# A change to a kernel

A Trainium2 kernel in Tile. Each change is traced through the code before it is run; then its result is given, and at the end why.

## The inputs

From the reference program:

~~~python
D_MODEL = 1024
BATCH = 1
SEQ = 256
DEPTH = 2
N_MIXERS = 2
N_ATTN_LAYERS = (DEPTH + 1) // 2
N_SSD_LAYERS = DEPTH // 2
MEM_LEN = 256
EPS = 1e-6
DA_HEAD_DIM = 64
DA_N_HEADS = D_MODEL // (2 * DA_HEAD_DIM)
DA_QK_WIDTH = DA_N_HEADS * 2 * DA_HEAD_DIM
DA_V_WIDTH = DA_N_HEADS * 2 * DA_HEAD_DIM
DA_IN_WIDTH = 2 * DA_QK_WIDTH + DA_V_WIDTH
Q_BLOCK = 128
ROPE_THETA = 10000.0
SSD_EXPAND = 2
SSD_D_INNER = SSD_EXPAND * D_MODEL
SSD_HEAD_DIM = 64
SSD_N_HEADS = SSD_D_INNER // SSD_HEAD_DIM
SSD_N_GROUPS = 8
SSD_HEADS_PER_GROUP = SSD_N_HEADS // SSD_N_GROUPS
SSD_D_STATE = 128
SSD_CONV_WIDTH = 4
SSD_CONV_DIM = SSD_D_INNER + 2 * SSD_N_GROUPS * SSD_D_STATE
SSD_IN_WIDTH = SSD_D_INNER + SSD_CONV_DIM + SSD_N_HEADS
SSD_CHUNK = 128
XA_N_HEADS = 4
XA_HEAD_DIM = D_MODEL // XA_N_HEADS
FFN_HIDDEN = 2816
kernel_name = "hybrid_diffattn_mamba2_macaron_memxattn"
~~~

The reference program's inputs, by name, type and shape:

~~~text
x: float32 [1, 256, 1024]
mem: float32 [1, 256, 1024]
positions: int32 [1, 256]
ffn1_norm: float32 [2, 1024]
ffn1_w_gate: float32 [2, 1024, 2816]
ffn1_w_up: float32 [2, 1024, 2816]
ffn1_w_down: float32 [2, 2816, 1024]
mix_norm: float32 [2, 1024]
da_w_in: float32 [1, 1024, 3072]
da_lambda_q1: float32 [1, 64]
da_lambda_k1: float32 [1, 64]
da_lambda_q2: float32 [1, 64]
da_lambda_k2: float32 [1, 64]
da_subln: float32 [1, 128]
da_w_out: float32 [1, 1024, 1024]
ssd_w_in: float32 [1, 1024, 6176]
ssd_conv_w: float32 [1, 4, 4096]
ssd_conv_b: float32 [1, 4096]
ssd_dt_bias: float32 [1, 32]
ssd_A_log: float32 [1, 32]
ssd_D: float32 [1, 32]
ssd_gnorm: float32 [1, 2048]
ssd_w_out: float32 [1, 2048, 1024]
xa_norm: float32 [2, 1024]
xa_mem_norm: float32 [2, 1024]
xa_w_q: float32 [2, 1024, 1024]
xa_w_kv: float32 [2, 1024, 2048]
xa_w_o: float32 [2, 1024, 1024]
ffn2_norm: float32 [2, 1024]
ffn2_w_gate: float32 [2, 1024, 2816]
ffn2_w_up: float32 [2, 1024, 2816]
ffn2_w_down: float32 [2, 2816, 1024]
final_norm: float32 [1024]
~~~

## The kernel

This version passes the check below. Parts that the changes do not touch are left out, as marked.

~~~python
from contextlib import ExitStack
import concourse.bass as bass
import concourse.tile as tile
from concourse import mybir
from concourse._compat import with_exitstack
F32 = mybir.dt.float32
F32R = mybir.dt.float32r
BF16 = mybir.dt.bfloat16
I32 = mybir.dt.int32
AF = mybir.ActivationFunctionType
ALU = mybir.AluOpType
AX = mybir.AxisListType
P = 128
S = 256
# ... lines 15 to 18 left out
EPS = 1e-6
AHEAD = 2
T = dict(gate=5.5, hid=3.0, turn=1.3, row=5.0, rot=5.5, probs=(1.0, 4.0, 7.0, 10.0), tp=8.5, heads=4.5, otp=6.5,
         xprobs=5.0, xtp=5.5, xo=3.0, evac=1.5)
TWO_PI = 6.283185307179586
C_ID, C_TRIU, C_MASK, C_INV, C_W = 0, 128, 256, 384, 416
# ... lines 25 to 30 left out
def _pieces(step):
# ... lines 32 to 36 left out
    for _ in range(3):
        c = Fraction(_b12(float(t)))
        out.append(float(c / Fraction(step)))
# ... lines 40 to 42 left out
def trunk(ctx, tc, a, out):
    nc = tc.nc
    const = ctx.enter_context(tc.tile_pool(name="const", bufs=1))
# ... lines 46 to 50 left out
    sm = ctx.enter_context(tc.tile_pool(name="sm", bufs=3))
# ... lines 52 to 59 left out
    def work(name, n=512, dt=F32):
        return wk.tile([P, n], dt, name=name, tag="v" if n <= 256 else "w")
    ident = const.tile([P, P], F32, name="ident")
    nc.scalar.dma_start(ident, a["cst"][:, C_ID:C_ID + P])
    rows0 = const.tile([KT + 1, P], F32, name="rows0")
    nc.scalar.dma_start(rows0, a["rows0"])
    h = [[const.tile([P, 512], F32, name=f"h{t}{c}") for c in range(2)] for t in range(2)]
# ... lines 67 to 72 left out
    cst = const.tile([P, C_W - P], F32, name="cst")
    triu = cst[:, C_TRIU - P:C_TRIU]
    neghalf = const.tile([P, 16], F32, name="neghalf")
    nc.gpsimd.memset(neghalf, -0.5)
    class Pipe:
# ... lines 78 to 80 left out
        def after(self, us, f):
            self.q.append((self.t + us, f))
# ... lines 83 to 89 left out
        def when(self, us, cond, f):
            self.after(us, lambda: f() if cond() else self.when(0.6, cond, f))
# ... lines 92 to 100 left out
    pipe = Pipe()
    units = []
    written = []
    class W:
        def __init__(self, src, k0, nk, c0, n):
            self.src, self.k0, self.nk, self.c0, self.n = src, k0, nk, c0, n
            self.t = None
        def load(self, k=None, nk=None):
# ... lines 109 to 116 left out
            nc.sync.dma_start(self.t[:, k:k + nk, :], self.src[r0:r0 + nk * P, self.c0:self.c0 + self.n]
                              .rearrange("(k p) c -> p k c", p=P))
    class Gran:
        def __init__(self, k0, nk, *parts, eng=None):
            self.k0, self.nk, self.parts, self.eng = k0, nk, parts, eng or nc.vector
            self.hi = None
        def split(self):
# ... lines 124 to 130 left out
            for w, c0, n in self.parts:
                w.load()
                src = w.t[:, self.k0 - w.k0:self.k0 - w.k0 + self.nk, c0:c0 + n]
                hv = self.hi[:, :, o:o + n]
                nc.scalar.copy(hv, src)
                self.eng.tensor_tensor(self.lo[:, :, o:o + n], src, hv.bitcast(F32), op=ALU.subtract)
# ... lines 137 to 143 left out
    def use(gr):
        for g in gr:
            ready(g.at + AHEAD + 1)
            yield g
    def run_units():
        for gs, _ in units:
            for g in gs:
                g.at = len(grans)
                grans.append(g)
# ... lines 153 to 168 left out
    def proj(kind, src, c0, ncol, norm, name, fins, eng=None):
        nk = 2048 // ncol
        ws = [W(src, k, nk, c0, ncol) for k in range(0, KT, nk)]
        for i, fin in enumerate(fins):
            def run(*gr, fin=fin):
                ps = v2(acc(name))
                for g in use(gr):
                    for k in range(g.nk):
                        kt = g.k0 + k
                        xh, xl = pipe.need(norm.x, kt)
                        for j in range(2):
                            js = slice(j * P, (j + 1) * P)
                            flags = (kt == 0 and j == 0, kt == KT - 1 and j == 1)
                            if kind == "a":
                                mm3(ps[:, j, :], g.hi[:, k, js], g.lo[:, k, js], xh, xl, *flags)
                            else:
                                mm3(ps[:, j, :], xh[:, js], xl[:, js], g.hi[:, k, :], g.lo[:, k, :], *flags)
                        pipe.pe(0.72)
                fin(ps)
            units.append(([Gran(k, 4, (ws[k // nk], 256 * i, 256), eng=eng if k and not i else None) for k in (0, 4)], run))
    def wide(parts, norm, name, fin, eng=None, single=False):
        ws = [[W(src, k, 4, c0, n) for k in range(0, KT, 4)] for src, c0, n in parts]
        def run(*gr):
            ps = [acc(name) for _ in range(2)]
            for g in use(gr):
                for k in range(g.nk):
                    kt = g.k0 + k
                    xh, xl = pipe.need(norm.x, kt)
                    if single and kt < 4:
                        for i, (l, r) in enumerate(((xh, g.hi), (xl, g.hi), (xh, g.lo))):
                            for t in range(2):
                                nc.tensor.matmul(ps[t], lhsT=l[:, t * P:(t + 1) * P], rhs=r[:, k, :],
                                                 start=kt == 0 and i == 0, stop=False)
                        pipe.pe(1.36)
                        continue
                    for t in range(2):
                        ts = slice(t * P, (t + 1) * P)
                        mm3(ps[t], xh[:, ts], xl[:, ts], g.hi[:, k, :], g.lo[:, k, :], kt == 0, kt == KT - 1)
                        pipe.pe(0.68)
            fin(ps)
        cut = [(k, 1) for k in range(KT)] if single else ((0, 2), (2, 2), (4, 2), (6, 2))
        units.append(([Gran(k, nk, *((w[k // 4], 0, n) for w, (_, _, n) in zip(ws, parts)),
                            eng=eng if k in ((3, 5) if single else (6,)) else None) for k, nk in cut], run))
    def out_b(src, nkt, lhs, fin, both=False):
        banks = [[], []]
        def run(*gr, half):
            if not banks[half]:
                banks[half] += [acc("out") for _ in range(2)]
            for g in use(gr):
                for k in range(g.nk):
                    kt = g.k0 + k
                    for t in range(2):
                        xh, xl = pipe.need(lhs, kt)
                        ts = slice(t * P, (t + 1) * P)
                        mm3(banks[half][t], xh[:, ts], xl[:, ts], g.hi[:, k, :], g.lo[:, k, :], kt == 0, kt == nkt - 1)
                        pipe.pe(0.68)
                    if kt == nkt - 1:
                        fin(half, banks[half])
        ks = range(0, nkt, 4)
        for half, k0 in ([(c, k) for k in ks for c in range(2)] if both else [(c, k) for c in range(2) for k in ks]):
            nk = min(4, nkt - k0)
            w = W(src, k0, nk, half * 512, 512)
            for k in range(k0, k0 + nk, 2):
                units.append(([Gran(k, 2, (w, 0, 512))], lambda *gr, half=half: run(*gr, half=half)))
    def split_act(dst_hi, dst_lo, src, scale):
        if not isinstance(src, (list, tuple)):
            dst_hi, dst_lo, src, scale = [dst_hi], [dst_lo], [src], [scale]
        for h_, s_, c_ in zip(dst_hi, src, scale):
# ... lines 237 to 245 stand in the diff
    class Norm:
        def __init__(self, gcol, first=False):
            self.g = gcol
            self.first = first
            self.src = h
            self.x = []
            self.ss = sm.tile([P, 16], F32, name="nss", tag="nss")
            self.n = 0
        def square(self, c):
            for t in range(2):
                junk = work("sq")
                nc.scalar.activation(junk, h[t][c], AF.Square, accum_out=self.ss[:, 2 * c + t:2 * c + t + 1])
            self.n += 1
            if self.n == 2:
                s = sm.tile([P, 16], F32, name="nsum", tag="nsum")
                nc.vector.tensor_tensor(s[:, 0:2], self.ss[:, 0:2], self.ss[:, 2:4], op=ALU.add)
                self.col = rpow(s[:, 0:2], 1.0 / D, 2, "rcol")
                if self.first:
                    pipe.after(1.5, self.scaled)
        def scaled(self):
            self.src = [[slot("hn") for _ in range(2)] for _ in range(2)]
            for c in range(2):
                for t in range(2):
                    nc.scalar.activation(self.src[t][c], h[t][c], AF.Copy, scale=self.col[:, t:t + 1])
                pipe.after(1.5 + 1.5 * c, lambda c=c: self.turn(c))
        def flip(self, c, i):
            ps = v2(small_ps("xt"))
            for j in range(2):
                f = (2 * i + j) * P
                for t in range(2):
                    nc.tensor.transpose(ps[:, j, t * P:(t + 1) * P], self.src[t][c][:, f:f + P], ident)
            return ps
        def put(self, k, *pss):
            x = [tuple(xp.tile([P, S], F32R, name=n, tag=n) for n in ("xh", "xl")) for _ in pss]
            split_act([xh for xh, _ in x], [xl for _, xl in x], pss, [self.g[:, k + j:k + j + 1] for j in range(len(pss))])
            self.x += x
        def turn(self, c):
            for i in range(2):
                ps = self.flip(c, i)
                self.put(4 * c + 2 * i, ps[:, 0, :], ps[:, 1, :])
        def add(self, c):
# ... lines 287 to 291 left out
    def v2(t, j=2):
        return t.rearrange("p (j t) -> p j t", j=j)
    def upd(scale, norm):
        def fin(c, ps):
            for t in range(2):
                if scale == 1.0:
                    nc.vector.tensor_tensor(h[t][c], ps[t], h[t][c], op=ALU.add)
                else:
                    nc.vector.scalar_tensor_tensor(h[t][c], ps[t], scale, h[t][c], op0=ALU.mult, op1=ALU.add)
            norm.add(c)
        return fin
    cols0 = const.tile([P, KT + 1], F32, name="cols0")
    def begin(norm):
        nc.scalar.activation(lam, neghalf[:, 0:4], AF.Silu)
# ... lines 306 to 319 left out
        for i in range(2):
            ps = norm.flip(0, i)
            for j in range(2):
                k = 2 * i + j
                norm.put(k, ps[:, j, :])
# ... lines 325 to 327 left out
        def second():
            a = [norm.flip(1, i) for i in range(2)]
            for k in (4, 5, 6, 7):
                norm.put(k, a[k // 2 - 2][:, k % 2, :])
# ... lines 332 to 334 left out
        pipe.after(9.5, lambda: [norm.square(c) for c in range(2)])
        pipe.after(8.0, load_params)
    first_norm = nrm = Norm(cols0)
    pos_i = const.tile([P, 2], I32, name="pos")
    rows12 = slot("rows12")[:, :2 * P].rearrange("p (i c) -> p i c", i=2)
    rowpos = {nm: r for nm, r, _ in _rows()}
    vec = const.tile([P, 96], F32, name="vec")
    dtb, alog, dsk = vec[:, 0:32], vec[:, 32:64], vec[:, 64:96]
# ... lines 343 to 346 left out
    memt = [const.tile([P, S], F32, name=f"mem{j}") for j in range(KT)]
    mcol = const.tile([P, 16], F32, name="mcol")
    mnat = [[None, None], [None, None]]
    cols1 = const.tile([P, P], F32, name="cols1")
    cols2 = const.tile([P, P], F32, name="cols2")
    cossin = const.tile([P, 4, 32], F32, name="cossin")
    cos, sin = cossin[:, 0:2, :], cossin[:, 2:4, :]
    lam = const.tile([P, 4], F32, name="lam")
    mask_bf = const.tile([P, 3 * P], BF16, name="mask_bf")
    id_bf = const.tile([P, P], BF16, name="id_bf")
# ... lines 357 to 365 left out
    def param_cols():
        for src, dst in ((rows12[:, 0, :], cols1), (rows12[:, 1, :], cols2)):
            ps = small_ps("pcol")
            nc.tensor.transpose(ps[:, :P], src, ident)
            nc.vector.tensor_copy(dst, ps[:, :P])
# ... lines 371 to 381 left out
    def mem_prep():
        mss = sm.tile([P, 16], F32, name="mss", tag="mss", bufs=1)
        for t in range(2):
            for c in range(2):
                junk = work("junkm", 512)
                nc.scalar.activation(junk, mnat[t][c], AF.Square, accum_out=mss[:, 2 * c + t:2 * c + t + 1])
        nc.vector.tensor_tensor(mss[:, 4:6], mss[:, 0:2], mss[:, 2:4], op=ALU.add)
        nc.vector.tensor_scalar(mcol[:, 2:4], mss[:, 4:6], 1.0 / D, EPS, op0=ALU.mult, op1=ALU.add)
        nc.gpsimd.tensor_tensor(mcol[:, 0:2], mcol[:, 2:4], neghalf[:, 0:2], op=ALU.pow)
        for t in range(2):
            for c in range(2):
                nc.scalar.activation(mnat[t][c], mnat[t][c], AF.Copy, scale=mcol[:, t:t + 1])
        def turn(j):
# ... lines 395 to 397 left out
            nc.scalar.copy(memt[j], ps[:, :S])
        for j in range(KT):
            pipe.after(6.0 + 1.0 * j, lambda j=j: turn(j))
    def lam_col():
        pr = work("lampr", 128).rearrange("p (c d) -> p c d", c=2)
        l4 = lqk.rearrange("p (c t) d -> p c t d", t=2)
        tc.keep_in_program_order(nc.vector.tensor_tensor(pr, l4[:, :, 0, :], l4[:, :, 1, :], op=ALU.mult))
        nc.vector.tensor_reduce(lam[:, 0:2], pr, axis=AX.X, op=ALU.add)
# ... lines 406 to 409 left out
    def rope_tables():
        def work(name, n):
            return sm.tile([P, 64], F32, name=name, tag=name, bufs=2)
        ang = work("ang", S)
# ... lines 414 to 419 left out
        tot = work("tot", S)
        rest = ang
        first = True
        for step in (2.0 ** 19, 2.0 ** 7, 2.0 ** -5):
            big = 1.5 * 2.0 ** 23 * step
            part = work("part", S)
            v.tensor_scalar(part, rest, big, big, op0=ALU.add, op1=ALU.subtract)
            nr = work("nrest", S)
# ... lines 428 to 430 left out
            f = work("frac", S)
            k = work("whole", S)
            v.tensor_scalar(f, part, c1, None, op0=ALU.mult)
            v.tensor_scalar(k, f, 12582912.0, 12582912.0, op0=ALU.add, op1=ALU.subtract)
            v.tensor_tensor(f, f, k, op=ALU.subtract)
            v.scalar_tensor_tensor(f, part, c2, f, op0=ALU.mult, op1=ALU.add)
            if first:
                v.scalar_tensor_tensor(tot, part, c3, f, op0=ALU.mult, op1=ALU.add)
                first = False
            else:
                v.scalar_tensor_tensor(f, part, c3, f, op0=ALU.mult, op1=ALU.add)
                v.tensor_tensor(tot, tot, f, op=ALU.add)
        v.scalar_tensor_tensor(tot, rest, 1.0 / TWO_PI, tot, op0=ALU.mult, op1=ALU.add)
        k = work("whole2", S)
        v.tensor_scalar(k, tot, 12582912.0, 12582912.0, op0=ALU.add, op1=ALU.subtract)
        v.tensor_tensor(tot, tot, k, op=ALU.subtract)
        neg = work("neg", S)
        v.scalar_tensor_tensor(neg, tot, -1.0, tot, op0=ALU.mult, op1=ALU.max)
        v.tensor_scalar(neg, neg, -1.0, 0.25, op0=ALU.mult, op1=ALU.add)
        v.tensor_scalar(tot, tot, TWO_PI, 3.1415925, op0=ALU.mult, op1=ALU.min)
        v.tensor_scalar(tot, tot, -3.1415925, None, op0=ALU.max)
        nc.scalar.activation(cos.rearrange("p t f -> p (t f)"), neg, AF.Sin, scale=TWO_PI)
        nc.scalar.activation(sin.rearrange("p t f -> p (t f)"), tot, AF.Sin)
    def ffn_hidden(nm, l, norm, extra=None):
        hid = []
        box = {}
        def gated(c, ps, n):
            def run():
                box[c] = [work("gs") for _ in range(2)]
                for t in range(2):
                    nc.scalar.activation(box[c][t][:, :n], ps[t][:, :n], AF.Silu, scale=norm.col[:, t:t + 1])
# ... lines 462 to 469 left out
        def up_fin(c, o=0, n=512):
            def fin(ps):
# ... lines 472 to 474 left out
                for t in range(2):
                    nc.vector.scalar_tensor_tensor(us[t][:, :n], ps[t][:, o:o + n], norm.col[:, t:t + 1], us[t][:, :n],
# ... lines 477 to 482 left out
        def turn(us, n):
            for i in range(0, n // P, 2):
                tp = v2(small_ps("htp"))
# ... lines 486 to 488 left out
                hi = v2(slot("hid_hi", F32R))
                lo = v2(slot("hid_lo", F32R))
                nc.scalar.copy(hi, tp)
                nc.vector.tensor_tensor(lo, tp, hi.bitcast(F32), op=ALU.subtract)
                for j in range(2):
                    hid.append((hi[:, j, :], lo[:, j, :]))
        wg, wu = a[nm + "_w_gate"][l], a[nm + "_w_up"][l]
        first = {} if units else dict(single=True, eng=nc.gpsimd)
        for c in range(HID // 512):
            wide([(wg, c * 512, 512)], norm, "gate", gate_fin(c), **first)
            first = {}
            wide([(wu, c * 512, 512)], norm, "up", up_fin(c))
        c = HID // 512
        wide([(wg, c * 512, 256), (wu, c * 512, 256)], norm, "gateup", up_fin(c, 256, 256))
        return hid
    def ffn(nm, l, norm, nxt, extra=None):
        hid = ffn_hidden(nm, l, norm, extra)
        out_b(a[nm + "_w_down"][l], NHT, hid, upd(0.5, nxt))
    def diff_attention(norm, nxt, kv):
        w_in = a["da_w_in"][0]
# ... lines 509 to 513 left out
        def tables():
            t = const.tile([P, 6, 32], F32, name="cossinr")
            for i in range(2):
                nc.vector.tensor_scalar(t[:, i, :], cos[:, i, :], norm.col[:, i:i + 1], None, op0=ALU.mult)
                nc.vector.tensor_scalar(t[:, 2 + i, :], sin[:, i, :], norm.col[:, i:i + 1], None, op0=ALU.mult)
            nc.vector.tensor_scalar(t[:, 4:6, :], t[:, 2:4, :], -1.0, None, op0=ALU.mult)
            tab["t"] = t
        def rope(ps, key):
            b4 = [P, 8, 2, 32]
            r = "p (h x f) -> p h x f"
            rot = []
            for t in range(2):
# ... lines 526 to 528 left out
                nc.vector.tensor_tensor(t1.rearrange(r, x=2, f=32), x, c.unsqueeze(1).unsqueeze(1).broadcast_to(b4), op=ALU.mult)
                o = t2.rearrange(r, x=2, f=32)
                b3 = [P, 8, 32]
                nc.vector.tensor_tensor(o[:, :, 0, :], x[:, :, 1, :], n.unsqueeze(1).broadcast_to(b3), op=ALU.mult)
                nc.vector.tensor_tensor(o[:, :, 1, :], x[:, :, 0, :], s.unsqueeze(1).broadcast_to(b3), op=ALU.mult)
                nc.gpsimd.tensor_tensor(t1, t1, t2, op=ALU.add)
                rot.append(t1)
            def turn():
                for i in range(2):
                    tp = v2(small_ps("qkt"))
# ... lines 539 to 542 left out
                    q = v2(slot("qk"))
                    nc.scalar.copy(q, tp)
# ... lines 545 to 559 left out
        def probs(c, j):
# ... lines 561 to 571 left out
            for b in range(2):
# ... lines 573 to 576 left out
                p = work("p", 384)
                nc.scalar.activation(p[:, 0:128], s[:, 0:128], AF.Exp, scale=0.125,
                                     bias=st[:, 4 + 2 * b:5 + 2 * b], accum_out=st[:, 8 + 2 * b:9 + 2 * b])
                nc.scalar.activation(p[:, 128:384], s[:, 128:384], AF.Exp, scale=0.125,
                                     bias=st[:, 5 + 2 * b:6 + 2 * b], accum_out=st[:, 9 + 2 * b:10 + 2 * b])
                ps.append(p)
            nc.vector.reciprocal(st[:, 12:16], st[:, 8:12])
            nc.vector.tensor_scalar(st[:, 14:16], st[:, 14:16], nlam, None, op0=ALU.mult)
            for qb, sl in ((0, slice(0, 128)), (1, slice(128, 384))):
                nc.vector.tensor_scalar(ps[0][:, sl], ps[0][:, sl], st[:, 12 + qb:13 + qb], None, op0=ALU.mult)
                nc.vector.scalar_tensor_tensor(ps[0][:, sl], ps[1][:, sl], st[:, 14 + qb:15 + qb], ps[0][:, sl],
                                               op0=ALU.mult, op1=ALU.add)
            def turn():
# ... lines 590 to 592 left out
                at = slot("at")[:, :384]
                nc.scalar.copy(at, tp[:, 0:384])
                ats[2 * c + j] = at
            pipe.after(T["tp"], turn)
        def v_fin(c0):
            def fin(pv):
                for c in range(c0, c0 + 2):
                    v = v2(slot("v"))
                    cs = slice((c - c0) * 256, (c - c0 + 1) * 256)
                    for t in range(2):
                        nc.scalar.activation(v[:, t, :], pv[t][:, cs], AF.Copy, scale=norm.col[:, t:t + 1])
                    pipe.when(T["heads"] + 1.5 * (c - c0), lambda c=c: {2 * c, 2 * c + 1} <= ats.keys(), lambda c=c, v=v: heads(c, v))
# ... lines 605 to 607 left out
        def heads(c, v):
            po = acc("po").rearrange("p (j q e) -> p j q e", j=2, q=2)
            for j in range(2):
                at = ats[2 * c + j]
                vs = v[:, :, j * P:(j + 1) * P]
                nc.tensor.matmul(po[:, j, 0, :], lhsT=at[:, 0:128], rhs=vs[:, 0, :], start=j == 0, stop=False)
                nc.tensor.matmul(po[:, j, 1, :], lhsT=at[:, 128:256], rhs=vs[:, 0, :], start=False, stop=False)
                nc.tensor.matmul(po[:, j, 1, :], lhsT=at[:, 256:384], rhs=vs[:, 1, :], start=False, stop=j == 1)
            ss = sm.tile([P, 16], F32, name="ss", tag="ss")
            pof = po.rearrange("p j q e -> p (j q) e")
            for i in range(4):
                junk = work("junk", S)
                nc.scalar.activation(junk[:, :P], pof[:, i, :], AF.Square, accum_out=ss[:, i:i + 1])
            rc = rpow(ss[:, 0:4], 1.0 / P, 4, "orc")
            on = work("on").rearrange("p (i e) -> p i e", i=4)
            nc.vector.tensor_tensor(on, pof, rc[:, 0:4].unsqueeze(2).broadcast_to([P, 4, P]), op=ALU.mult)
            def turn():
# ... lines 625 to 630 left out
                for j in range(2):
                    ot[2 * c + j] = (hi[:, j * S:(j + 1) * S], lo[:, j * S:(j + 1) * S])
            pipe.after(T["otp"], turn)
        for c in range(2):
            wide([(w_in, c * 512, 512)], norm, "q", proj_fin(("q", c)))
            wide([(w_in, 1024 + c * 512, 512)], norm, "k", proj_fin(("k", c)))
        for c in range(2):
            wide([(w_in, 2048 + c * 512, 512)], norm, "v", v_fin(2 * c))
        kv.k_units(kv.k_split, cs=(0,))
        out_b(a["da_w_out"][0], KT, ot, upd(1.0, nxt), both=True)
    def split2(src, name):
        hi = v2(slot(name + "_hi", F32R))
        lo = v2(slot(name + "_lo", F32R))
        nc.scalar.copy(hi, src)
        nc.vector.tensor_tensor(lo, src, hi.bitcast(F32), op=ALU.subtract)
        return hi, lo
    class MemKV:
# ... lines 648 to 655 left out
        def prep(self):
            self.x.clear()
            for j in range(KT):
                if j % 2 == 0:
                    mh, ml = slot("mh", F32R), slot("ml", F32R)
                xh, xl = (m[:, j % 2 * S:(j % 2 + 1) * S] for m in (mh, ml))
                split_act(xh, xl, memt[j], self.g[:, j:j + 1])
                self.x.append((xh, xl))
        def k_units(self, then=None, cs=(0, 2)):
            def fin(c):
                def run(ps):
# ... lines 667 to 670 left out
                    k = v2(slot("mk"))
                    pipe.after(T["evac"], lambda: nc.scalar.copy(k, ps))
                    self.k[c] = k
                return run
            for c in cs:
                proj("a", a["xa_w_kv"][self.l], c * 256, 512, self, "mk", [fin(c), fin(c + 1)])
    def cross_attention(l, norm, kv, nxt):
# ... lines 678 to 680 left out
        def q_fin(c):
            def fin(ps):
# ... lines 683 to 686 left out
                if not sq:
                    sq.append(sm.tile([P, 16], F32, name="xsq", tag="xsq", bufs=2))
                    nc.vector.tensor_scalar(sq[0][:, 0:2], norm.col[:, 0:2], 0.0625, None, op0=ALU.mult)
# ... lines 690 to 692 left out
        def probs(c, q):
            sc = v2(acc("xs"))
# ... lines 695 to 702 left out
            p = v2(work("xp"))
            for qb in range(2):
                nc.scalar.activation(p[:, qb, :], sc[:, qb, :], AF.Exp, scale=sq[0][:, qb:qb + 1],
                                     bias=st[:, 2 + qb:3 + qb], accum_out=st[:, 4 + qb:5 + qb])
# ... lines 707 to 709 left out
            def turn():
                tp = v2(small_ps("xtp"))
# ... lines 712 to 715 left out
            pipe.after(T["xtp"], turn)
        def v_fin(c0):
            def fin(ps):
                vs = {c: (v2(slot("mv_hi", F32R)), v2(slot("mv_lo", F32R))) for c in (c0, c0 + 1)}
                def part(c, t):
                    return ps[t][:, (c - c0) * 256:(c - c0 + 1) * 256]
                for t in range(2):
                    for c in vs:
                        nc.scalar.copy(vs[c][0][:, t, :], part(c, t))
                    for c in vs:
                        nc.vector.tensor_tensor(vs[c][1][:, t, :], part(c, t), vs[c][0][:, t, :].bitcast(F32), op=ALU.subtract)
                for c, (vh, vl) in vs.items():
                    pipe.when(T["xo"] + 1.0 * (c - c0), lambda c=c: c in pts, head(c, vh, vl))
            return fin
        def head(c, vh, vl):
            def run():
                po = v2(acc("xo"))
                for e in range(2):
                    for m in range(2):
                        es = slice(e * P, (e + 1) * P)
                        mm3(po[:, e, :], vh[:, m, es], vl[:, m, es], pts[c][0][:, m, :], pts[c][1][:, m, :],
                            e == 0 and m == 0, e == 1 and m == 1)
                hi, lo = split2(po, "xo")
                for e in range(2):
                    ot[2 * c + e] = (hi[:, e, :], lo[:, e, :])
            return run
        if l == 0:
            kv.k_units(kv.k_split, cs=(2,))
        for c in (0, 2):
            proj("a", a["xa_w_q"][l], c * 256, 512, norm, "xq", [q_fin(c), q_fin(c + 1)])
        for c in (0, 2):
            wide([(a["xa_w_kv"][l], 1024 + c * 256, 512)], kv, "mv", v_fin(c))
        out_b(a["xa_w_o"][l], KT, ot, upd(1.0, nxt), both=True)
    def ssd(norm, nxt, kv):
        w_in = a["ssd_w_in"][0]
        gn = cols1[:, rowpos["ssd_gnorm"]:rowpos["ssd_gnorm"] + 16]
        cb_ = cols1[:, rowpos["ssd_conv_b"]:rowpos["ssd_conv_b"] + 32]
        d32 = [P, 2, 32]
        dt = const.tile(d32, F32, name="dt")
        av = const.tile(d32, F32, name="av")
# ... lines 756 to 761 stand in the diff
        yt = [None] * 16
        S_ = [{} for _ in range(8)]
        evac = T["evac"]
        def z0_dt_unit():
            w, w2 = W(w_in, 0, KT, 0, 256), W(w_in, 0, KT, 6144, 32)
            def run(*gr):
                ps = [acc("zdt")[:, :288] for _ in range(2)]
                for g in use(gr):
                    for k in range(g.nk):
                        kt = g.k0 + k
                        for t in range(2):
                            xh, xl = pipe.need(norm.x, kt)
                            mm3(ps[t], xh[:, t * P:(t + 1) * P], xl[:, t * P:(t + 1) * P],
                                g.hi[:, k, :], g.lo[:, k, :], kt == 0, kt == KT - 1)
                            pipe.pe(0.4)
                def then():
                    zs0 = v2(slot("zs"))
                    for t in range(2):
                        nc.scalar.copy(zs0[:, t, :], ps[t][:, 0:256])
                    held.append(zs0)
                    dt_steps([p[:, 256:288] for p in ps])
                pipe.after(evac, then)
            units.append(([Gran(k, n, (w, 0, 256), (w2, 0, 32)) for k, n in ((0, 3), (3, 3), (6, 2))], run))
        def dt_steps(pd):
            xd = const.tile(d32, F32, name="dtx")
            u = const.tile(d32, F32, name="dtu")
            s = const.tile(d32, F32, name="dts")
            s2 = const.tile(d32, F32, name="dts2")
            nega = const.tile([P, 32], F32, name="nega")
            for t in range(2):
                v.tensor_tensor(xd[:, t, :], pd[t], dtb, op=ALU.add)
            v.scalar_tensor_tensor(u, xd, -1.0, xd, op0=ALU.mult, op1=ALU.min)
            nc.scalar.activation(nega, alog, AF.Exp)
            def second():
                nc.scalar.activation(u, u, AF.Exp)
                pipe.after(1.0, third)
            def third():
                v.tensor_scalar(s, u, 2.0, None, op0=ALU.add)
                v.reciprocal(s, s)
                v.tensor_tensor(s, s, u, op=ALU.mult)
                v.tensor_tensor(s2, s, s, op=ALU.mult)
                v.tensor_scalar(dt, s2, 2.0 / 17, None, op0=ALU.mult)
                for c in (15, 13, 11, 9, 7, 5, 3):
                    v.scalar_tensor_tensor(dt, dt, 2.0 / c, s2, op0=ALU.add, op1=ALU.mult)
# ... lines 806 to 811 stand in the diff
            pa = small_ps("acs")
            nc.tensor.matmul(pa[:, 0:64], lhsT=triu, rhs=av.rearrange("p t h -> p (t h)"), start=True, stop=False)
            nc.tensor.matmul(pa[:, 64:96], lhsT=triu[:, P - 1:P].broadcast_to([P, P]), rhs=av[:, 0, :],
                             start=False, stop=True)
            pt = small_ps("acst")
            for c in range(2):
                nc.tensor.matmul(pt[0:32, c * P:(c + 1) * P], lhsT=av[:, c, :], rhs=triu, start=c == 0, stop=c == 1)
            def out_of_psum():
                acst = const.tile([32, 2, P], F32, name="acst")
                v.tensor_copy(acst, pt[0:32, 0:2 * P].rearrange("p (c l) -> p c l", c=2))
                v.tensor_copy(acs, pa[:, 0:64].rearrange("p (t h) -> p t h", t=2))
                v.tensor_tensor(dte, pa[:, 64:96], acs[:, 0, :], op=ALU.subtract)
                scr = dram.tile([32, 2, P], F32, name="scr")
                nc.sync.dma_start(scr, acst)
                def exps():
                    nc.scalar.activation(eacs, acs[:, 1, :], AF.Exp)
                    nc.scalar.activation(dte, dte, AF.Exp)
                pipe.after(1.5, exps)
                def spread(g):
                    for c in range(2):
# ... lines 832 to 842 stand in the diff
            for r in range(4):
                i = 4 * g + r
                nc.scalar.activation(e[:, r, :], e[:, r, :], AF.Relu, scale=-1.0, bias=acs[:, c, i:i + 1])
        def decay2(g):
            for c in range(2):
                nc.scalar.activation(E[g, c], E[g, c], AF.Exp, scale=-1.0)
        def conv(ps, ch, name, wait):
            o = v2(slot(name))
            def tap(k, j):
# ... lines 852 to 858 stand in the diff
                for k in (2, 1, 0):
# ... lines 860 to 871 stand in the diff
            return t.unsqueeze(2).broadcast_to([P, 4, 64])
# ... lines 873 to 884 stand in the diff
            hs = slice(4 * g, 4 * g + 4)
            s = S_[g]
            def xs_fin(ps):
# ... lines 888 to 900 stand in the diff
                tb = small_ps("tb")
                nc.tensor.transpose(tb[:, 0:P], s["b"][:, 0:P], ident)
                pcb = small_ps("pcb").rearrange("p (c l) -> p c l", l=P)
                for c in range(2):
                    cs = slice(c * P, (c + 1) * P)
# ... lines 906 to 914 stand in the diff
            def turn_x():
                tx = v2(small_ps("tx"))
                for t in range(2):
                    for j in range(2):
                        nc.tensor.transpose(tx[:, t, j * P:(j + 1) * P], s["xs"][:, j, t * P:(t + 1) * P], ident)
                def go():
                    xn = v2(slot("xn"))
                    nc.scalar.copy(xn, tx)
                    xd = v2(slot("xd"))
                    r24 = "p t (r e) -> p t r e"
                    bh = [P, 2, 4, 64]
                    nc.gpsimd.tensor_tensor(xd.rearrange(r24, r=4), xn.rearrange(r24, r=4),
                                            dt[:, :, hs].unsqueeze(3).broadcast_to(bh), op=ALU.mult)
# ... lines 928 to 936 stand in the diff
                nc.tensor.matmul(pst, lhsT=s["bn"], rhs=s["xe"], start=True, stop=True)
                py = v2(acc("py"))
                for c in range(2):
                    for r in range(4):
                        e = slice(r * 64, (r + 1) * 64)
                        nc.tensor.matmul(py[:, c, e], lhsT=E[g, c][:, r, :], rhs=s["xd"][:, c, e],
                                         start=c == 0 and r == 0, stop=c == 1 and r == 3)
                def go():
                    s["st"] = work("state", S)
                    nc.scalar.copy(s["st"], pst)
                    s["y"] = v2(slot("y"))
                    v.tensor_tensor(s["y"], py, s["xn"], op=ALU.add)
                    pipe.when(2.5, lambda: "zs" in s, state)
                pipe.after(evac, go)
            def state():
                pof = small_ps("pof")[:, :S]
                nc.tensor.matmul(pof, lhsT=s["c"][:, P:2 * P], rhs=s["st"], start=True, stop=True)
                y = s["y"]
                ss = sm.tile([P, 16], F32, name="yss", tag="ss")
# ... lines 956 to 962 stand in the diff
                    for t in range(2):
                        junk = work("junk", S)
                        nc.scalar.activation(junk, y[:, t, :], AF.Square, accum_out=ss[:, t:t + 1])
                def scale():
                    for t in range(2):
# ... lines 968 to 974 stand in the diff
                ty = v2(small_ps("ty"))
                for j in range(2):
                    for t in range(2):
                        nc.tensor.transpose(ty[:, j, t * P:(t + 1) * P], s["y"][:, t, j * P:(j + 1) * P], ident)
                def go():
                    hi = v2(slot("y_hi", F32R))
                    lo = v2(slot("y_lo", F32R))
                    js = range(2)
                    split_act([hi[:, j, :] for j in js], [lo[:, j, :] for j in js], [ty[:, j, :] for j in js],
                              [gn[:, 2 * g + j:2 * g + j + 1] for j in js])
                    for j in js:
                        yt[2 * g + j] = (hi[:, j, :], lo[:, j, :])
                pipe.after(0.7, go)
            crosses[g] = cross
            return xs_fin, z_fin
        written.append(len(units))
        kv.k_units(cs=(0,))
        z0_dt_unit()
        kv.k_units(cs=(2,))
        for i in range(4):
# ... lines 995 to 1006 stand in the diff
        y = h
        fn = []
        fss = sm.tile([P, 16], F32, name="fss", tag="fss", bufs=1)
        def final_gain():
            for c in range(2):
                fn.append(slot("fn"))
                nc.gpsimd.dma_start(fn[c], a["vec"][352 + c * 512:352 + (c + 1) * 512].partition_broadcast(P))
        hid = ffn_hidden("ffn2", 1, norm, {4: final_gain})
        def mms(o, t, g, k, cs, kt, stop):
            xh, xl = pipe.need(hid, kt)
            ts = slice(t * P, (t + 1) * P)
            mm3(o, xh[:, ts], xl[:, ts], g.hi[:, k, cs], g.lo[:, k, cs], kt == 0, stop)
            pipe.pe(0.68 * (cs.stop - cs.start) / 512)
        def evac(o, t, q):
            yv = y[t][q // 2][:, q % 2 * 256:q % 2 * 256 + 256]
            nc.vector.scalar_tensor_tensor(yv, o, 0.5, yv, op0=ALU.mult, op1=ALU.add)
            junk = work("junk", S)
            nc.vector.scalar_tensor_tensor(junk, yv, 1.0, yv, op0=ALU.mult, op1=ALU.mult,
                                           accum_out=fss[:, 4 * t + q:4 * t + q + 1])
            if q == 2:
                nc.vector.tensor_reduce(fss[:, 8 + t:9 + t], fss[:, 4 * t:4 * t + 3], axis=AX.X, op=ALU.add)
                nc.vector.tensor_scalar(fss[:, 8 + t:9 + t], fss[:, 8 + t:9 + t], 1.0 / D, EPS,
                                        op0=ALU.mult, op1=ALU.add)
            rc = fss[:, 12 + t:13 + t]
            if q == 3:
                nc.vector.scalar_tensor_tensor(fss[:, 10 + t:11 + t], fss[:, 4 * t + 3:4 * t + 4], 1.0 / D,
                                               fss[:, 8 + t:9 + t], op0=ALU.mult, op1=ALU.add)
                nc.gpsimd.tensor_tensor(rc, fss[:, 10 + t:11 + t], neghalf[:, 0:1], op=ALU.pow)
            gain = fn[q // 2][:, q % 2 * 256:q % 2 * 256 + 256]
            if q < 3:
                nc.vector.tensor_tensor(yv, yv, gain, op=ALU.mult)
                return
            cols = out[0, t * P:(t + 1) * P, :].rearrange("p (q c) -> p q c", q=4)
            quarter = [y[t][i // 2][:, i % 2 * 256:i % 2 * 256 + 256] for i in range(4)]
            nc.vector.scalar_tensor_tensor(yv, yv, rc, gain, op0=ALU.mult, op1=ALU.mult)
            nc.sync.dma_start(cols[:, 3, :], yv)
            for i in (0, 1):
                nc.scalar.activation(quarter[i], quarter[i], AF.Copy, scale=rc)
                nc.scalar.dma_start(cols[:, i, :], quarter[i])
            nc.vector.tensor_scalar(quarter[2], quarter[2], rc, None, op0=ALU.mult)
            nc.sync.dma_start(cols[:, 2, :], quarter[2])
        for half in range(2):
            banks = {}
            def run(*gr, half=half, banks=banks):
                ready(gr[-1].at + AHEAD)
                last_ = gr[-1].k0 + gr[-1].nk == NHT
                keys = [(0, 0, 512)] + ([(1, 0, 256), (1, 256, 512)] if half else [(1, 0, 512)])
                for t, c0, c1 in keys:
# ... lines 1055 to 1061 left out
                    if last_:
                        for q in range((c1 - c0) // 256):
                            evac(b[:, q * 256:(q + 1) * 256], t, 2 * half + c0 // 256 + q)
            cuts = [4, 4, 4, 4, 6] if half else [4, 4, 4, 4, 4, 2]
            k0 = 0
            for nk in cuts:
                ws = {k: W(a["ffn2_w_down"][1], k, min(4, k0 + nk - k), half * 512, 512) for k in range(k0, k0 + nk, 4)}
                units.append(([Gran(k, 2, (ws[k0 + (k - k0) // 4 * 4], 0, 512)) for k in range(k0, k0 + nk, 2)], run))
# ... lines 1070 to 1087 left out
def _rows():
    out, r = [], 0
    for nm, n in (("ffn1_norm", 16), ("mix_norm", 16), ("xa_norm", 16), ("xa_mem_norm", 16), ("ffn2_norm", 16),
                  ("ssd_gnorm", 16), ("ssd_conv_b", 32), ("ssd_conv_w", 128)):
        out.append((nm, r, n))
# ... lines 1093 to 1115 left out
def kernel(**inputs):
# ... lines 1117 to 1123 left out
    out = nc.dram_tensor("out_0_dram", (1, S, D), F32, kind="ExternalOutput").ap()
# ... lines 1125 to 1128 left out
~~~

## The check

Each version is built for the chip and then run in the instruction-level simulator with its race detector on. The run must end, and the outputs must be finite and agree with the reference within bounds. A version can fail by a data race, a semaphore race, a deadlock, NaN or inf, wrong values, a read of memory that it has not written, or a refusal by the build. The simulator fills memory that was never written with NaN and refuses most reads of bytes that still belong to an earlier tile. Tile gives a tile its slot at its first write; tiles of one tag take their slots in the order in which the code first writes them, while other ready work may be reordered; a deadlock over slots is found when the kernel is built. The race detector takes semaphore waits and drains, with what follows from them, as order. Queue order serves between TensorE's matmuls and transposes, except in the row-tile case below; on another engine it does not order a compute instruction's write after an earlier compute instruction's read, whatever the distance. It also counts as data races, when nothing orders them, two engines on one PSUM bank and 32-partition quadrant, reads included; two matmuls from different row tiles of one tiling mode into one bank and quadrant; and two Pool instructions in which different Q7 cores both read or both write the same 16 partitions, the cores being counted from each operand's start partition. A wait on an engine's compute instruction covers its earlier compute instructions. Most reads of SBUF or PSUM bytes last written under another tensor's name are refused, padding included.

## Change 1, to the kernel above

~~~diff
--- before.py
+++ after.py
@@ -237,9 +237,9 @@
             nc.scalar.activation(h_, s_, AF.Copy, scale=c_)
         for h_, l_, s_, c_ in zip(dst_hi, dst_lo, src, scale):
             nc.vector.scalar_tensor_tensor(l_, s_, c_, h_.bitcast(F32), op0=ALU.mult, op1=ALU.subtract)
-    def rpow(src, scale, n, name):
+    def rpow(src, scale, n, name, eps=EPS):
         m = sm.tile([P, 16], F32, name="msq", tag="msq")
-        nc.vector.tensor_scalar(m[:, :n], src, scale, EPS, op0=ALU.mult, op1=ALU.add)
+        nc.vector.tensor_scalar(m[:, :n], src, scale, eps, op0=ALU.mult, op1=ALU.add)
         c = sm.tile([P, 16], F32, name=name, tag=name)
         nc.gpsimd.tensor_tensor(c[:, :n], m[:, :n], neghalf[:, :n], op=ALU.pow)
         return c
@@ -756,6 +756,7 @@
         acs = const.tile(d32, F32, name="acs")
         eacs = const.tile([P, 32], F32, name="eacs")
         dte = const.tile([P, 32], F32, name="dte")
+        dskh = const.tile([P, 32], F32, name="dskh")
         E = {}
         held = []
         v = nc.vector
@@ -806,6 +807,8 @@
                 v.scalar_tensor_tensor(dt, dt, 2.0, s, op0=ALU.add, op1=ALU.mult)
                 v.scalar_tensor_tensor(dt, xd, 0.0, dt, op0=ALU.max, op1=ALU.add)
                 v.scalar_tensor_tensor(av, dt, -1.0, nega.unsqueeze(1).broadcast_to(d32), op0=ALU.mult, op1=ALU.mult)
+                v.tensor_scalar(dt, dt, 0.5, None, op0=ALU.mult)
+                v.tensor_scalar(dskh, dsk, 0.5, None, op0=ALU.mult)
                 pipe.after(5.0, sums)
             pipe.after(1.0, second)
         def sums():
@@ -832,11 +835,11 @@
                         E[g, c] = slot("E").rearrange("p (r l) -> p r l", r=4)
                         nc.sync.dma_start(E[g, c], scr[4 * g:4 * g + 4, c, :].partition_broadcast(P))
                 for g in range(8):
-                    pipe.after(0.5 if g < 4 else 24.0 + 7.0 * (g - 4), lambda g=g: spread(g))
+                    at = (9.0, 36.0, 47.0, 64.5, 80.5, 98.0, 114.0, 120.0)[g]
+                    pipe.after(max(0.5, at - 16.0), lambda g=g: spread(g))
                     for c in range(2):
-                        i = 2 * g + c
-                        pipe.after(6.0 + 1.3 * i if g < 4 else 33.0 + 4.0 * (i - 8), lambda g=g, c=c: decay(g, c))
-                    pipe.after((14.0, 16.0, 33.5, 36.0, 67.5, 70.0, 72.5, 75.0)[g], lambda g=g: decay2(g))
+                        pipe.after(max(6.0, at - 4.5) + 1.5 * c, lambda g=g, c=c: decay(g, c))
+                    pipe.after(at, lambda g=g: decay2(g))
             pipe.after(0.7, out_of_psum)
         def decay(g, c):
             e = E[g, c]
@@ -852,7 +855,8 @@
                 return cols2[:, k * 32 + ch[j]:k * 32 + ch[j] + 1]
             def taps():
                 for j in range(2):
-                    nc.scalar.activation(o[:, j, :], ps[:, j, :], AF.Copy, scale=tap(3, j))
+                    nc.scalar.activation(o[:, j, :], ps[:, j, :], AF.Identity, scale=tap(3, j),
+                                         bias=cb_[:, ch[j]:ch[j] + 1])
                 for j in range(2):
                     pipe.after(1.5 * j, lambda j=j: others(j))
             def others(j):
@@ -860,12 +864,20 @@
                     d = 3 - k
                     v.scalar_tensor_tensor(o[:, j, d:], ps[:, j, :S - d], tap(k, j), o[:, j, d:],
                                            op0=ALU.mult, op1=ALU.add)
-            def silu():
-                for j in range(2):
-                    nc.scalar.activation(o[:, j, :], o[:, j, :], AF.Silu, bias=cb_[:, ch[j]:ch[j] + 1])
             pipe.after(evac, taps)
-            pipe.after(wait, silu)
+            pipe.after(wait, lambda: silu2(o, o, o, v))
             return o
+        def silu2(dst, src, keep, eng):
+            th = work("th")
+            if isinstance(src, list):
+                for t in range(2):
+                    nc.scalar.activation(th[:, t * S:(t + 1) * S], src[t], AF.Tanh, scale=0.5)
+                for t in range(2):
+                    v.scalar_tensor_tensor(dst[:, t, :], th[:, t * S:(t + 1) * S], 1.0, src[t], op0=ALU.add, op1=ALU.mult)
+            else:
+                th = v2(th)
+                nc.scalar.activation(th, src, AF.Tanh, scale=0.5)
+                eng.scalar_tensor_tensor(dst, th, 1.0, keep, op0=ALU.add, op1=ALU.mult)
         def r4(t):
             return t.rearrange("p (r e) -> p r e", r=4)
         def b4(t):
@@ -873,12 +885,12 @@
         def bc_fin(i, which):
             def fin(ps):
                 ch = (16 if which == "b" else 24) + 2 * i
-                t = conv(ps, (ch, ch + 1), which, 12.3 if which == "b" else 6.7)
+                t = conv(ps, (ch, ch + 1), which, 6.5)
                 for j in range(2):
                     g = 2 * i + j
                     S_[g][which] = t[:, j, :]
                     if which == "c":
-                        pipe.after(10.0 + 2.5 * j, crosses[g])
+                        pipe.after(10.0 + (6.0 if i == 3 else 18.0) * j, crosses[g])
             return fin
         crosses = {}
         def group(g):
@@ -888,13 +900,12 @@
                 s["xs"] = conv(ps, (2 * g, 2 * g + 1), "xs", 6.5)
                 if g == 0:
                     s["zs"] = held.pop()
-                    pipe.after(6.5, lambda: nc.scalar.activation(s["zs"], s["zs"], AF.Silu))
+                    pipe.after(1.0, lambda: silu2(s["zs"], s["zs"], s["zs"], v))
                 pipe.after(9.5, turn_x)
             def z_fin(ps):
                 zs = v2(slot("zs"))
                 def go():
-                    for t in range(2):
-                        nc.scalar.activation(zs[:, t, :], ps[t], AF.Silu)
+                    silu2(zs, ps, None, v)
                     s["zs"] = zs
                 pipe.after(evac, go)
             def cross():
@@ -906,9 +917,10 @@
                     nc.tensor.matmul(pcb[:, c, :], lhsT=s["b"][:, cs], rhs=s["c"][:, cs], start=c == 0, stop=c == 1)
                 def go():
                     s["bn"] = work("bn", P)
-                    nc.scalar.copy(s["bn"], tb[:, 0:P])
+                    nc.scalar.mul(s["bn"], tb[:, 0:P], 0.5)
                     cbm = work("cbm", S).rearrange("p (c l) -> p c l", c=2)
-                    v.tensor_tensor(cbm, pcb[:, 0:2, :], triu.unsqueeze(1).broadcast_to([P, 2, P]), op=ALU.mult)
+                    v.scalar_tensor_tensor(cbm, pcb[:, 0:2, :], 0.25, triu.unsqueeze(1).broadcast_to([P, 2, P]),
+                                           op0=ALU.mult, op1=ALU.mult)
                     for c in range(2):
                         v.tensor_tensor(E[g, c], E[g, c], cbm[:, c, :].unsqueeze(1).broadcast_to([P, 4, P]), op=ALU.mult)
                 pipe.after(evac, go)
@@ -928,9 +940,9 @@
                     xe = work("xe", S)
                     nc.gpsimd.tensor_tensor(r4(xe), r4(xd[:, 0, :]), b4(dte[:, hs]), op=ALU.mult)
                     nc.gpsimd.tensor_tensor(xn.rearrange(r24, r=4), xn.rearrange(r24, r=4),
-                                            dsk[:, hs].unsqueeze(1).unsqueeze(3).broadcast_to(bh), op=ALU.mult)
+                                            dskh[:, hs].unsqueeze(1).unsqueeze(3).broadcast_to(bh), op=ALU.mult)
                     s.update(xn=xn, xd=xd, xe=xe)
-                    pipe.after(8.5, inner)
+                    pipe.when(8.5, lambda: "bn" in s, inner)
                 pipe.after(evac, go)
             def inner():
                 pst = small_ps("pst")[:, :S]
@@ -956,7 +968,7 @@
                 rc = []
                 def gate():
                     yo = work("yo", S)
-                    v.tensor_tensor(r4(yo), r4(pof), b4(eacs[:, hs]), op=ALU.mult)
+                    v.scalar_tensor_tensor(r4(yo), r4(pof), 0.5, b4(eacs[:, hs]), op0=ALU.mult, op1=ALU.mult)
                     v.tensor_tensor(y[:, 1, :], y[:, 1, :], yo, op=ALU.add)
                     v.tensor_tensor(y, y, s["zs"], op=ALU.mult)
                 def square():
@@ -968,7 +980,7 @@
                         nc.scalar.activation(y[:, t, :], y[:, t, :], AF.Copy, scale=rc[0][:, t:t + 1])
                 pipe.after(evac, gate)
                 pipe.after(evac + 4.5, square)
-                pipe.after(evac + 7.0, lambda: rc.append(rpow(ss[:, 0:2], 1.0 / 256, 2, "yrc")))
+                pipe.after(evac + 7.0, lambda: rc.append(rpow(ss[:, 0:2], 1.0 / 256, 2, "yrc", 4 * EPS)))
                 pipe.after(evac + 10.0, scale)
                 pipe.after(evac + 13.0, turn_y)
             def turn_y():
@@ -995,12 +1007,18 @@
             fx, fz = zip(group(2 * i), group(2 * i + 1))
             proj("a", w_in, 4096 + 256 * i, 256, norm, "b", [bc_fin(i, "b")])
             proj("a", w_in, 5120 + 256 * i, 256, norm, "c", [bc_fin(i, "c")])
-            proj("a", w_in, 2048 + 512 * i, 512, norm, "xs", fx)
+            def xs(j):
+                proj("a", w_in, 2048 + 512 * i + 256 * j, 256, norm, "xs", [fx[j]])
+            xs(0)
+            if i == 3:
+                xs(1)
             if i == 0:
                 proj("b", w_in, 256, 256, norm, "z", [lambda ps, f=fz[1]: f([ps[:, t, :] for t in range(2)])])
             else:
                 wide([(w_in, 512 * i, 512)], norm, "z",
                      lambda ps, fz=fz: [f([p[:, j * 256:(j + 1) * 256] for p in ps]) for j, f in enumerate(fz)])
+            if i < 3:
+                xs(1)
         out_b(a["ssd_w_out"][0], 16, yt, upd(1.0, nxt), both=True)
         written.append(len(units))
     def last(norm):
~~~

### Trace

**Step 1. Hunks in order.**
- `rpow` gains `eps=EPS`, used as an immediate on an SBUF tile.
- `dskh` is a new const tile [P, 32] F32, 128 bytes per partition.
- `third` adds a halving of `dt` in place and `dskh = 0.5 * dsk`.
- `out_of_psum` gets new times for `spread`, `decay` and `decay2`, which touch `E` slots and the sync queue.
- `conv` puts the bias into the first tap through `AF.Identity`. The new `silu2` replaces Silu and takes a `work("th")` tile, tag "w".
- `bc_fin` has wait 6.5 for both kinds and new `crosses` times.
- `xs_fin` and `z_fin` call `silu2`.
- `cross` scales `bn` by 0.5 and `cbm` by 0.25.
- `go` in `turn_x` uses `dskh`, and `inner` waits for "bn".
- `gate` multiplies `pof` by 0.5, and `yrc` uses `4 * EPS`.
- The `xs` projection is cut into two 256-column ones, with `z` between them for i < 3.

**Step 2. What silu2 computes.** `th = tanh(0.5 x)`, then `(th + 1.0) * x`. Since silu(x) = x(1 + tanh(x/2))/2, the result is twice silu. So `xs`, `b`, `c` and `zs` are all doubled, and every consumer must carry a factor.

**Step 3. Does each factor cancel?**
- `xd = xn * dt`: 2xs times dt/2 is right.
- `xn * dskh`: 2xs times D/2 is right.
- `bn`: 0.5 times 2b is b.
- `pcb` is 4·b·c, and 0.25 restores it.
- `pst` = `bn` against `xe`, and `xe` comes from the correct `xd`, so `state` is unscaled. `pof` is 2c times state, and 0.5 restores it.
- `y * zs` is 2y, so its mean square is 4m. `rpow` gives (4m + 4·EPS)^-0.5, half of the wanted factor, and 2y times half is right.

No doubled tensor is left without its factor.

**Step 4. Is dt halved before `av` uses it?** `v.scalar_tensor_tensor(av, dt, -1.0, nega...)` comes before `v.tensor_scalar(dt, dt, 0.5, ...)`. Tile tracks the write after read, so the decay sums see the full dt. The printed users of `dt` after that are the `xd` products in `go`, which run long after `third`. `dskh` is written in `third` from `dsk`, a slice of `vec`; its load is among lines left out, though the old code read `dsk` as well. Its only reader is the Pool multiply in `go`, later in code order.

**Step 5. conv.** Old: Copy with scale, taps, then Silu with bias. New: `Identity(scale * ps + bias)`, then taps k = 2, 1, 0 added on columns d = 1, 2, 3 onward. The first columns keep the bias, so the sum is equal. The Trainium skill gives ACTIVATE as func(scale·in + bias) with per-partition pointers for both, and PSUM input is allowed. `cb_[:, ch[j]:ch[j]+1]` is [P, 1], as before. Callback times after a fin: taps 1.5, `others(0)` about 1.5, `others(1)` about 3.0, `silu2` 6.5. All taps precede the tanh.

**Step 6. Operands of silu2.** In the list branch, `src[t]` is [P, 256] in PSUM and `th[:, t*S:(t+1)*S]` is SBUF: one PSUM input. `z_fin` always receives a list: the i = 0 lambda builds one, and the wide lambda builds one per group. In the other branch, `o` and the held `zs` are [P, 2, 256], and `v2(th)` has the same shape. Could ScalarE read one half of a bank while VectorE reads the other? For wide z, the tanh of group 2i+1 and the multiply of group 2i touch one bank. Both are accesses to one PSUM tensor, and Tile serializes same-bank pairs of two engines within a tensor.

**Step 7. The th slot.** `th` is 512 wide, tag "w". It is written and read within one call, so its slot is not held across callbacks. The other long-lived work tiles here (`bn`, `xe`, `state`) are 256 or narrower and take tag "v".

**Step 8. Is decay2 issued before the cross that multiplies E?** Model time starts at the end of `z0_dt_unit`. `out_of_psum` comes at 1.5 + 1 + 1 + 5 + 0.7 = 9.2. k_units takes 11.52, each 256-wide proj 5.76, each wide 10.88. The c fins fall at 23.04, 51.84, 85.76 and 119.68.
- First, g0: decay2 at 18.2, E product at 23.04 + 10 + 1.5 = 34.5.
- g1: 45.2 against 52.5. g2: 56.2 against 63.3. g3: 73.7 against 81.3.
- Middle, g4: 89.7 against 97.3. g5: 107.2 against 115.3.
- g6: 123.2 against 131.2. Last, g7: 129.2 against 137.2.

Every margin is near 7 µs or more. Within a group, spread is at `at - 16` (g0 at 0.5), decay at `at - 4.5` and `at - 3` (g0 at 6 and 7.5), decay2 at `at`. Order holds.

**Step 9. inner against bn.** xs fins: g0 28.8, g1 40.32, g5 108.16, g7 131.2. `go` of `turn_x` adds 11, inner another 8.5: g1 59.8 against bn 52.5, g5 127.7 against 115.3, g7 150.7 against 137.2. A late case is held by `pipe.when(8.5, lambda: "bn" in s, inner)`, and the E product is issued in the same callback as `bn`.

**Step 10. Slot and bank pressure.** The old code spread all eight E pairs by 9.2 + 45 = 54.2; the new one spreads g7 at 113.2, so fewer E slots are live together. Late in the run g5, g6 and g7 hold six. The b and c slots live longer for odd groups (g1 to 52.5), two slots per i. For i = 3 the order xs(0), xs(1), z is kept, so `py` meets the four open `out_b` banks at the same points as before: g7 inner at 150.7 in both. In "v", bn and xe of g6 and g7 make four live, also as before. Buffer counts are left out, but no sum grows clearly.

**Step 11. Split proj.** With ncol 256, nk = 8: one W over eight k, Grans at k 0 and 4, column offset 0. This is the form already used for b and c. Unit and Gran counts stay two units of two Grans, so look-ahead indices match. `xs(j)` is called at once, so `fx` and `i` bind correctly.

**Step 12. Weighing.** The factors cancel, reads follow writes in code order, and operands are legal. The riskiest access is the product into `E[g, c]` in `cross`, which would corrupt values if it came before `decay2`; the line with `at = (9.0, 36.0, ...)` sets it about 7 µs or more earlier for every group. Remaining doubt is unseen buffer counts. The forecast is a pass.

Verdict before the run: it passes the check (chance of passing: 87 in 100).

### Result

The version passed the check. It also gave the right result on a Trainium2 chip.

## Why change 1 passed

A near version produced NaN or inf:

~~~text
NonfiniteError: dt.float32@E_8163_set:[[512, 128], [1, 512]]_acted has 191 nonfinite elements, 0.29144287109375%
~~~

From that version to this one:

~~~diff
--- before.py
+++ after.py
@@ -836,9 +836,9 @@
                         nc.sync.dma_start(E[g, c], scr[4 * g:4 * g + 4, c, :].partition_broadcast(P))
                 for g in range(8):
-                    at = 45.0 * (g // 2) + (0.0, 6.0 if g == 7 else 20.0)[g % 2]
-                    pipe.after(max(0.5, at - 18.0), lambda g=g: spread(g))
+                    at = (9.0, 36.0, 47.0, 64.5, 80.5, 98.0, 114.0, 120.0)[g]
+                    pipe.after(max(0.5, at - 16.0), lambda g=g: spread(g))
                     for c in range(2):
-                        pipe.after(max(6.0, at - 6.0) + 1.5 * c, lambda g=g, c=c: decay(g, c))
-                    pipe.after(max(9.0, at - 2.0), lambda g=g: decay2(g))
+                        pipe.after(max(6.0, at - 4.5) + 1.5 * c, lambda g=g, c=c: decay(g, c))
+                    pipe.after(at, lambda g=g: decay2(g))
             pipe.after(0.7, out_of_psum)
         def decay(g, c):
~~~

The place most easily broken is the order, in code, of `decay`, `decay2` and the product `v.tensor_tensor(E[g, c], E[g, c], cbm...)`. Tile keeps dependencies in the order the code issues them, so the issue order of the callbacks decides it, which the `pipe.after` delays and the end of each unit set.

Here `at = (9.0, 36.0, 47.0, 64.5, 80.5, 98.0, 114.0, 120.0)[g]` with `pipe.after(at, ...)` puts the exponential before the product. Counted from the end of `z0_dt_unit`, with 9.2 to `out_of_psum`, g5 exponentiates at 107.2 and multiplies at 115.3. The smallest margin is about 7.1, at g2.

In the near version g5 has `at` 110: its Relus come at 113.2 and 114.7, the product at 115.3, and `decay2` at 117.2. The exponential then takes `-1.0` times a product that may be negative and large, so it can overflow. The message names an E tile, a 512-wide ACTIVATE result, with 191 nonfinite elements of 65,536; g5 fits, but so may g4, whose `decay2` at 97.2 is all but level with its product at 97.3, closer than this model of time can settle; the id does not name the group. For g6 and g7 both Relu and Exp fall after the product. A Relu output is nonnegative, so finite inputs there would give finite, wrong values (not run alone).

The trace in hindsight. The forecast was right. Step 8 decided it: it set `decay2` against the E product for all eight groups, which is the order the near version loses. Recounted, the c fins at 23.04, 51.84, 85.76 and 119.68 and the margins, from 7.1 up to 16.3, hold. One statement in step 10 is false: the c slot of g1 is not free at 52.5, since `state` reads `s["c"]` again at about 63.8 (59.8 for `inner`, then 1.5 and 2.5); only b is done by then. Step 10 rested on left-out buffer counts; the passing build settles that no slot deadlock arises. Step 4 left the load of `vec` unseen, and the pass settles that too in the simulator.

To carry over. When callbacks that transform a tile in place are moved to new times, compute for every group, the last ones included, when each transform and its consumer is issued, since the consumer may overtake only some groups.
